# A change to a kernel

A Trainium2 kernel in raw Bass. Each change is traced through the code before it is run; then its result is given, and at the end why.

## The inputs

From the reference program:

~~~python
D_MODEL = 1024
BATCH = 1
SEQ = 512
DEPTH = 2
HEAD_DIM = 64
GROUP_HEADS = 4
GROUP_WIDTH = GROUP_HEADS * HEAD_DIM
N_GROUPS = 4
D_MIX = N_GROUPS * GROUP_WIDTH
NSA_HEADS = GROUP_HEADS
GDN_HEADS = GROUP_HEADS
MLSTM_HEADS = GROUP_HEADS
CMP_STRIDE = 16
CMP_BLOCK = 2 * CMP_STRIDE
CMP_HIDDEN = 256
SLC_BLOCK = 64
N_SLC = 16
N_LOCAL_SLC = 2
WINDOW = 512
Q_BLOCK = 128
FORCE = 1e6
N_BUCKETS = 32
MAX_DISTANCE = 128
SC_WIDTH = 3
GDN_CONV = 4
GDN_CHUNK = 64
MLSTM_CHUNK = 64
D_FF = 2816
N_SUBLAYERS = 3
EPS = 1e-6
D_IN = sum(s for _, s in IN_LAYOUT)
D_MIX_2 = D_MODEL
D_SGU = D_MIX_2 // 2
SGU_GROUPS = 4
SGU_GROUP_DIM = D_SGU // SGU_GROUPS
CHUNK = 128
D_ATTN = D_MIX_2 - D_SGU
N_HEADS = 4
HEAD_DIM_2 = D_ATTN // N_HEADS // 2
V_HEAD_DIM = 2 * HEAD_DIM_2
ROT_DIM = HEAD_DIM_2 // 4
ROPE_THETA = 500000.0
CONV_WIDTH = 3
D_IN_2 = 2 * D_SGU + 3 * D_ATTN
_first_inputs = second_inputs
_narrow_inputs = second_inputs
_drawn_inputs = setup_inputs
def setup_inputs(seed=0):
    out = dict(first_inputs(seed))
    for name, value in second_inputs(seed + 1).items():
        if name != "x":
            out[name + "_2"] = value
    return out
def setup_inputs(seed=0):
    import zlib
    import numpy as np
    out = dict(_drawn_inputs(seed))
    spreads = {}
    factors = {'q_norm_g': 8.0,
     'k_norm_g': 8.0,
     'gdn_norm_g': 8.0,
     'mlstm_norm_g': 8.0,
     'mix_norm_g': 2.828,
     'lambda_q1_2': 4.917,
     'lambda_k1_2': 3.483}
    for name, (base, spread) in spreads.items():
        noise = np.random.default_rng([zlib.crc32(name.encode()), seed]).standard_normal(out[name].shape)
        drawn = base * np.exp(spread * noise) if base else spread * noise
        out[name] = jnp.asarray(drawn.astype(out[name].dtype))
    for name, factor in factors.items():
        out[name] = (out[name] * factor).astype(out[name].dtype)
    return out
~~~

## The kernel

This version passes the check below. Parts that the changes do not touch are left out, as marked.

~~~python
from contextlib import ExitStack
import numpy as np
import concourse.bass as bass
from concourse import mybir
F32 = mybir.dt.float32
F32R = mybir.dt.float32r
I32 = mybir.dt.int32
ALU = mybir.AluOpType
ACT = mybir.ActivationFunctionType
AX = mybir.AxisListType
P = 128
T = 512
TT = T // P
D = 1024
KT = D // P
L = 2
FF = 2816
FT = FF // P
KH = FT // 2
EPS = 1e-6
NMOD = 9 * KT
N_NEXT = 3 * KT
ADA1 = 5 * KT // 2
ADA2 = 4 * KT // 2
U_UP1 = 0
# ... lines 26 to 33 left out
C_NORM = 0
C_ADAB = C_NORM + 3 * KT
# ... lines 36 to 46 left out
C_POS = C_SMA + 1
C_END1 = C_POS + 16
# ... lines 49 to 71 left out
H = 4
HD = 64
NB = 32
# ... lines 75 to 91 left out
    at = {}
# ... lines 93 to 161 left out
    at = {}
# ... lines 163 to 187 left out
X_ID, X_ONE, X_BO, X_CM, X_CMT, X_SA, X_CS, X_SG, X_EPS = 0, P, 2 * P, 3 * P, 4 * P, 5 * P, 5 * P + 4, 5 * P + 32, 5 * P + 33
# ... lines 189 to 194 left out
X_END = X_I2 + 32
WARM = 4
# ... lines 197 to 202 stand in the diff
    "h_hi": 24, "h_lo": 24, "mixc_in0": 16, "mixc_in1": 16, "mixc_in2": 16, "mixc_in3": 16, "pm": 30, "cv": 24,
# ... lines 204 to 314 left out
def build(nc, a, out):
    ctx = ExitStack()
    with ctx:
# ... lines 318 to 320 left out
        def place(name, shape, dt=F32, at=None):
            size = 4 * int(np.prod(shape[1:]))
            if at is None:
                at = top[0]
                top[0] += (size + 31) // 32 * 32
            return nc.alloc_sbuf_tensor_at(name, shape, dt, offset=at)
        TB = 4 * T
        o_h = base + KT * TB
        o_g = o_h + 2 * KT * TB
        xT = place("xT", [P, KT, T])
# ... lines 331 to 342 left out
        sumsq = place("sumsq", [P, T])
        sqt = place("sqt", [P, T])
        rstd = place("rstd", [P, T])
        xn = place("xn", [P, 2, T])
        hf = place("hf", [P, 2, T])
# ... lines 348 to 350 left out
        cst = place("cst", [P, X_END])
        pars = [place(f"par{i}", [P, max(C_END1, E_END)]) for i in range(2)]
        par = pars[0]
        mod = place("mod", [P, NMOD + N_NEXT])
        modA = place("modA", [P, 3 * KT])
# ... lines 356 to 359 left out
        bm = place("bm", [P, H, T])
        o_cst_end["cb"] = top[0]
        cb = place("cb", [P, TT, H, 32])
        tab = place("tab", [NB + 1, H])
        assert top[0] <= nc.sbuf_usable_end - 64, top[0] - nc.sbuf_usable_end
# ... lines 365 to 383 stand in the diff
        w2v = pmv("w2v", 33.25, [P, 2, HD])
# ... lines 385 to 478 left out
        ident = cst[:, X_ID:X_ID + P]
        ones = cst[:, X_ONE:X_ONE + P]
# ... lines 481 to 487 left out
        bank = [ctx.enter_context(nc.psum_tensor(f"bank{i}", [P, 512], F32)) for i in range(8)]
        def col(c, n=1):
            return par[:, c:c + n]
        def bc(ap, shape):
            return ap.broadcast_to(shape)
        S = Names()
        layer_sems = []
        names = {}
        def sem(name, layered=True):
            s = ctx.enter_context(nc.semaphore(name))
            if layered:
                layer_sems.append(s)
                names[s.num] = name
            return s
        S.const_in = sem("const_in", False)
        S.x_in = sem("x_in", False)
        S.x_turned = sem("x_turned", False)
        S.x_copied = sem("x_copied", False)
        S.tab_in = sem("tab_in", False)
        S.tab_set = sem("tab_set", False)
        S.bias_ps = sem("bias_ps", False)
        S.bias_sb = sem("bias_sb", False)
        S.bias_out = sem("bias_out", False)
        S.skew_in = sem("skew_in", False)
        S.bm_ps = sem("bm_ps", False)
        S.bm_set = sem("bm_set", False)
        S.cb_set = sem("cb_set", False)
        S.fin = sem("fin", False)
        S.stored0 = sem("stored0", False)
        S.stored1 = sem("stored1", False)
        S.pos_in = sem("pos_in", False)
        S.trig_v = sem("trig_v", False)
        S.trig_a = sem("trig_a", False)
        S.flat = sem("flat", False)
        S.t_hi = sem("t_hi", False)
        S.t_lo = sem("t_lo", False)
        S.cond = sem("cond", False)
# ... lines 525 to 530 stand in the diff
        S.w_hi = sem("w_hi")
        S.w_lo = sem("w_lo")
        S.w_used = sem("w_used")
        S.sil = sem("sil")
        S.g_mul = sem("g_mul")
        S.g_hi = sem("g_hi")
        S.g_lo = sem("g_lo")
        S.x_new = sem("x_new")
        S.x_half = sem("x_half")
        S.par_in = sem("par_in", False)
        S.ada_in0 = sem("ada_in0")
        S.ada_in1 = sem("ada_in1")
        S.ada_in2 = sem("ada_in2")
        S.ada_in3 = sem("ada_in3")
        S.ada_sum = sem("ada_sum")
        S.ada_done = sem("ada_done")
        S.mod_set = sem("mod_set")
        S.pool = sem("pool")
        S.sumsq = sem("sumsq")
        S.ms = sem("ms")
        S.ln = sem("ln")
        S.rstd = sem("rstd")
        S.last_sq = sem("last_sq")
        S.hf_a = sem("hf_a")
        S.hf = sem("hf")
        S.h_hi_a = sem("h_hi_a")
        S.h_hi = sem("h_hi")
        S.h_lo = sem("h_lo")
        S.mixc_in0 = sem("mixc_in0")
        S.mixc_in1 = sem("mixc_in1")
        S.mixc_in2 = sem("mixc_in2")
        S.mixc_in3 = sem("mixc_in3")
        S.pm = sem("pm")
        S.cv = sem("cv")
        S.conv_silu = sem("conv_silu")
        S.g_sig = sem("g_sig")
        S.sm_v = sem("sm_v")
        S.sm_a = sem("sm_a")
        S.ar_ps = sem("ar_ps")
        S.colp = sem("colp")
        S.b_pool = sem("b_pool")
        S.b_cv = sem("b_cv")
        S.b_ss = sem("b_ss")
        S.b_rs = sem("b_rs")
        S.n_sq = sem("n_sq")
        S.n_ss = sem("n_ss")
        S.n_rs = sem("n_rs")
        S.n_out = sem("n_out")
        S.d_nmp = sem("d_nmp")
        S.d_nm = sem("d_nm")
        S.d_vt = sem("d_vt")
        S.d_vd = sem("d_vd")
        S.d_one = sem("d_one")
        S.d_s = sem("d_s")
        S.d_wd = sem("d_wd")
        S.d_wt = sem("d_wt")
        S.d_nd = sem("d_nd")
        S.d_post = sem("d_post")
        S.d_sv = sem("d_sv")
        S.o_sq = sem("o_sq")
        S.o_v = sem("o_v")
        S.o_rs = sem("o_rs")
        S.o_t = sem("o_t")
        S.c_kt = sem("c_kt")
        S.c_v1 = sem("c_v1")
        S.c_vt = sem("c_vt")
        S.c_a = sem("c_a")
        S.c_bp = sem("c_bp")
        S.c_gp = sem("c_gp")
        S.c_grp = sem("c_grp")
        S.c_v2 = sem("c_v2")
        S.c_kk = sem("c_kk")
        S.c_kq = sem("c_kq")
        S.c_qd = sem("c_qd")
        S.c_xt = sem("c_xt")
        S.c_nk = sem("c_nk")
        S.c_z = sem("c_z")
        S.c_zc = sem("c_zc")
        S.c_xz = sem("c_xz")
        S.c_xu = sem("c_xu")
        S.c_zp = sem("c_zp")
        S.c_pu = sem("c_pu")
        S.c_u = sem("c_u")
        S.c_uc = sem("c_uc")
        S.c_w = sem("c_w")
        S.c_wc = sem("c_wc")
        S.c_wp = sem("c_wp")
        S.c_vn = sem("c_vn")
        S.c_o = sem("c_o")
        S.c_od = sem("c_od")
        S.c_sp = sem("c_sp")
        S.c_st = sem("c_st")
        S.a_x2 = sem("a_x2")
        S.a_x2h = sem("a_x2h")
        S.a_x2l = sem("a_x2l")
        S.a_v = sem("a_v")
        S.a_hid = sem("a_hid")
        S.a_v6 = sem("a_v6")
        S.a_yc = sem("a_yc")
        S.a_he = sem("a_he")
        S.a_kc = sem("a_kc")
        S.a_kcs = sem("a_kcs")
        S.a_kcr = sem("a_kcr")
        S.a_vt = sem("a_vt")
        S.a_cl = sem("a_cl")
        S.a_cv = sem("a_cv")
        S.a_ce = sem("a_ce")
        S.a_ct = sem("a_ct")
        S.a_ctc = sem("a_ctc")
        S.a_co = sem("a_co")
        S.a_s = sem("a_s")
        S.a_l = sem("a_l")
        S.a_nm = sem("a_nm")
        S.a_e = sem("a_e")
        S.a_t = sem("a_t")
        S.a_tc = sem("a_tc")
        S.a_pv = sem("a_pv")
        S.a_yv = sem("a_yv")
        S.y_hi = sem("y_hi")
        S.y_lo = sem("y_lo")
        S.w_in = [S.w_in0, S.w_in1]
        S.ws_in = S.ada_in0
        S.bs_in = S.ada_in1
        S.ws_set = S.b_pool
        S.lam_v = S.b_cv
        S.lam_ps = S.b_ss
        S.lam_e = S.b_rs
        S.gelu = S.conv_silu
        S.rot_ps = S.c_kt
        S.rot_cos = S.c_qd
        S.rot_sin = S.c_v1
        S.rot_x = S.c_v2
        S.va_t = S.d_vt
        S.va_sb = S.d_vd
        S.vg_t = S.c_vt
        S.vg_sb = S.c_a
        S.mixed = S.c_u
        S.mix_b = S.c_uc
        S.mix_y = S.c_w
        S.s_ps = S.a_s
        S.s_max = S.a_l
        S.s_neg = S.a_nm
        S.s_exp = S.a_e
        S.s_small = S.a_v
        S.s_diff = S.a_cv
        S.s_t = S.a_t
        S.s_tsb = S.a_tc
        S.s_val = S.a_pv
        S.s_y = S.a_yv
# ... lines 680 to 686 stand in the diff
        base = {}
        def begin(l):
            nonlocal par
            par = pars[l % 2]
            for s in layer_sems:
                base[s.num] = min(l, L) * FIRST_COUNTS.get(names[s.num], 0) + max(l - L, 0) * SECOND_COUNTS.get(names[s.num], 0)
        def at(s, n):
            return base[s.num] + n
        block = ctx.enter_context(nc.Block())
# ... lines 696 to 721 stand in the diff
                sp.dma_start(wR[n][:, 0:tiles, :], src).then_inc(S.w_in[n], 16)
# ... lines 723 to 726 left out
            def stream(ubase, count, w, l, tiles, third=False):
# ... lines 728 to 731 left out
                with sp.Fori(2 if third else 0, count // 2) as i:
                    for n in range(2):
                        unit(ubase + 2 * i + n, w[l, 2 * i + n], tiles, n)
            def stream_ada(ubase, w, aw, l, norm, turns, done):
                def tiles(t, parity, wait=True):
                    if wait:
                        sp.wait_ge(S.ada_done, at(S.ada_done, done + t - 1))
# ... lines 739 to 765 stand in the diff
                    for i in range(2):
                        unit(U_IN + 2 * n + i, a["w_mix"][l, 2 * n + i], KT, i)
# ... lines 768 to 808 left out
        def _(act):
            def hi(u, count, tiles, n, first=False):
                act.wait_ge(S.w_in[n], at(S.w_in[n], 16 * count))
                if not first:
                    act.wait_ge(S.w_used, at(S.w_used, u - 1))
                act.activation(wH[n][:, 0:tiles, :], wR[n][:, 0:tiles, :], ACT.Copy).then_inc(S.w_hi, 1)
            def hi_third(u):
                act.wait_ge(S.w_in[0], at(S.w_in[0], 16 * (u // 2 + 1)))
                act.activation(third[0][:, :, :], wR[0][:, 0:KT, :], ACT.Copy).then_inc(S.w_hi, 1)
            def seam_third(u):
                log_exp()
                act.wait_ge(S.w_in[0], at(S.w_in[0], 16 * (u // 2 + 1)))
# ... lines 821 to 827 stand in the diff
                    act.wait_ge(S.w_used, at(S.w_used, ubase + 2 * i + 1))
                    if later(at(S.g_mul, gbase + i)):
                        act.wait_ge(S.g_mul, at(S.g_mul, gbase + i))
                    act.activation(sil[:, :], bank[0][:, :], ACT.Silu).then_inc(S.sil, 1)
# ... lines 832 to 837 stand in the diff
            def plain(ubase, pairs, tiles, next_tiles, ahead=0, between=None):
                if ahead:
                    hi_ahead(ubase, 0, 1, tiles)
                with act.Fori(ahead, pairs - 1) as i:
# ... lines 842 to 856 left out
            def last_norm(n):
                for e, c in enumerate(HALVES):
                    act.wait_ge(S.ms, at(S.ms, 2 * n + e + 1))
                    inverse_root(rstd[:, c], bank[MS_BANK[e]][:, 0:W2], 1.0 / D, eps, S.rstd)
            def norm(n, sub, start=False):
                last_norm(n)
                for e, c in enumerate(HALVES):
                    if e:
                        act.wait_ge(S.hf, at(S.hf, KT * n + 1))
                    else:
                        act.wait_ge(S.hf_a, at(S.hf_a, n + 1))
                    act.activation(hH[:, 0, c], hf[:, 0, c], ACT.Identity,
                                   bias=mod[:, 3 * sub * KT:3 * sub * KT + 1]).then_inc(S.h_hi if e else S.h_hi_a, 1)
                for k in range(1, KT):
# ... lines 871 to 879 stand in the diff
            def inverse_root(dst, src, scale, bias, out):
# ... lines 881 to 989 left out
            def mix_c():
# ... lines 991 to 1020 left out
                for t in range(TT):
                    act.wait_ge(S.c_o, at(S.c_o, t + 1))
                    act.activation(OD[:, t, :], bank[5 + t % 2][:, 0:H * HD], ACT.Copy).then_inc(S.c_od, 1)
# ... lines 1024 to 1027 left out
            def mix_out():
# ... lines 1029 to 1031 left out
                for k, tile in enumerate(Y_TILES):
# ... lines 1033 to 1048 stand in the diff
                norm(1, 1)
# ... lines 1050 to 1137 left out
            def up2(ubase, next_tiles):
# ... lines 1139 to 1142 left out
                def turn(i, tiles):
                    if later(i):
                        hi_ahead(ubase, i, 0, tiles)
                    act.wait_ge(S.w_used, at(S.w_used, ubase + 2 * i + 1))
                    act.wait_ge(S.g_mul, at(S.g_mul, i))
                    last_tap(i, 0)
                    act.wait_ge(S.f_conv, at(S.f_conv, 4 * i + 2))
                    act.activation(sil[:, :], xn[:, 0, :], ACT.Silu).then_inc(S.sil, 1)
                    act.wait_ge(S.w_used, at(S.w_used, ubase + 2 * i + 2))
                    last_tap(i, 1)
                    hi_ahead(ubase, i, 1, tiles)
# ... lines 1154 to 1177 left out
            last_norm(0)
# ... lines 1179 to 1215 stand in the diff
                                  ALU.subtract).then_inc(S.w_lo, 1)
            def lo(u, tiles, n):
# ... lines 1218 to 1224 stand in the diff
                        dve.wait_ge(S.ada_in[s], at(S.ada_in[s], 8 * (done + i - parity) + 16))
                        dots(adaw[s][:, :], acc[:, parity, j:j + 1]).then_inc(S.ada_sum, 1)
                    dve.wait_ge(S.ada_sum, at(S.ada_sum, 2 * (done + i) + 2))
                    dve.tensor_copy(mod[:, bass.ds(N_NEXT + 2 * (done + i), 2)], acc[:, parity, :]).then_inc(S.ada_done, 1)
                def turn(i, tiles):
                    if later(i):
                        lo(ubase + 2 * i + 2, tiles, 0)
                    dve.wait_ge(S.sil, at(S.sil, gbase + i + 1))
                    dve.wait_ge(S.w_used, at(S.w_used, ubase + 2 * i + 2))
                    dve.tensor_tensor(gf[:, :], bank[1][:, :], sil[:, :], ALU.mult).then_inc(S.g_mul, 1)
                    dve.wait_ge(S.g_mul, at(S.g_mul, gbase + i + 1))
                    dve.tensor_copy(gH[:, i, :], gf[:, :]).then_inc(S.g_hi, 1)
                    dve.wait_ge(S.g_hi, at(S.g_hi, gbase + i + 1))
                    dve.tensor_tensor(gL[:, i, :], gf[:, :], gH[:, i, :].bitcast(F32), ALU.subtract).then_inc(S.g_lo, 1)
                    lo(ubase + 2 * i + 3, tiles, 1)
# ... lines 1240 to 1246 stand in the diff
                dve.wait_ge(S.ada_done, at(S.ada_done, done + turns))
                with dve.Fori(turns, FT - 1) as i:
                    turn(i, KT)
                turn(FT - 1, next_tiles)
            def add_to_x(m, b, sub):
                dve.scalar_tensor_tensor(xT[:, m, :], bank[b][:, :], gate[:, bass.ds(sub * KT + m, 1)],
                                         xT[:, m, :], ALU.mult, ALU.add).then_inc(S.x_new, 1)
            def add_last(b, sub):
                for e, c in enumerate(HALVES):
                    dve.scalar_tensor_tensor(xT[:, KT - 1, c], bank[b][:, c], gate[:, sub * KT + KT - 1:sub * KT + KT],
                                             xT[:, KT - 1, c], ALU.mult, ALU.add).then_inc(S.x_new if e else S.x_half, 1)
# ... lines 1258 to 1287 left out
            def project_in(ubase, count, bcol, next_tiles):
                def turn(i, tiles):
                    for n in range(2):
                        if n or later(i):
                            lo(ubase + 2 * i + n + 2, tiles, n)
                        dve.wait_ge(S.w_used, at(S.w_used, ubase + 2 * i + n + 1))
                        if bcol is None:
                            dve.tensor_copy(pm[:, 2 * i + n, :], bank[n][:, :]).then_inc(S.pm, 1)
                        else:
                            dve.tensor_scalar(pm[:, 2 * i + n, :], bank[n][:, :], par[:, bass.ds(bcol + 2 * i + n, 1)], None,
                                              ALU.add).then_inc(S.pm, 1)
# ... lines 1299 to 1302 left out
            def project_out(ubase, sub, next_tiles, ahead=None):
                def turn(i):
                    for n in range(2):
                        if n or later(i):
                            lo(ubase + 2 * i + n + 2, KT, n)
                        dve.wait_ge(S.w_used, at(S.w_used, ubase + 2 * i + n + 1))
                        add_to_x(2 * i + n, n, sub)
# ... lines 1310 to 1320 left out
            def norm(n, sub, start=False):
# ... lines 1322 to 1334 left out
                low(0, HALVES[1]).then_inc(S.h_lo, 1)
                for k in range(1, KT + 1):
                    if k < KT:
                        if k >= 2:
                            dve.wait_ge(S.h_lo, at(S.h_lo, KT * n + k - 1))
                        high(k)
# ... lines 1341 to 1349 stand in the diff
                if d == 0:
                    dve.tensor_scalar(dst, src, col(wcol + taps - 1), None, ALU.mult).then_inc(sem, 1)
# ... lines 1352 to 1405 left out
            def compressed_keys():
                dve.wait_ge(S.a_kcr, at(S.a_kcr, 1))
                for e in range(2):
                    r = slice(e * HD, (e + 1) * HD)
# ... lines 1410 to 1415 stand in the diff
                dve.wait_ge(S.a_cv, at(S.a_cv, 1))
# ... lines 1417 to 1508 left out
            def logits_a(n, h):
# ... lines 1510 to 1515 stand in the diff
                    dve.wait_ge(S.a_s, at(S.a_s, 4 * n + h + 1))
                    dve.tensor_tensor_reduce(LL[b][:, h, 0:w], bank[2 + h % 2][:, 0:w], bm[:, h, 384 - P * i:384 - P * i + w],
# ... lines 1518 to 1636 left out
            def mix_c():
# ... lines 1638 to 1729 left out
                for j in range(2):
                    y = pm[:, PB_B + j, :]
                    dve.scalar_tensor_tensor(y, y, col(C_MIXB + j), bank[2][:, :], ALU.mult, ALU.mult).then_inc(S.n_out, 1)
# ... lines 1733 to 1740 left out
            def scaled(s, done):
                dve.scalar_tensor_tensor(modA[:, s * KT:(s + 1) * KT], mod[:, (3 * s + 1) * KT:(3 * s + 2) * KT], 1.0,
                                         col(C_NORM + s * KT, KT), ALU.add, ALU.mult).then_inc(S.mod_set, 1)
# ... lines 1744 to 1749 stand in the diff
            def prepare1(l):
                begin(l)
                dve.wait_ge(S.par_in, 16 * (l + 1))
                dve.tensor_tensor(mod[:, 0:N_NEXT], mod[:, NMOD:NMOD + N_NEXT], col(C_ADAB, N_NEXT), ALU.add).then_inc(S.mod_set, 1)
                dve.wait_ge(S.mod_set, at(S.mod_set, 1))
                scaled(0, 1)
            def prepare2(l):
                begin(L + l)
                dve.wait_ge(S.par_in, 16 * (L + l + 1))
                dve.tensor_copy(modA[:, 0:2 * KT], par[:, E_NORM:E_NORM + 2 * KT]).then_inc(S.mod_set, 1)
                if l == 0:
                    dve.memset(mod[:, 0:4 * KT], 0.0)
                    dve.memset(gate[:, 0:2 * KT], 1.0).then_inc(S.flat, 1)
                    dve.wait_ge(S.flat, 1)
# ... lines 1764 to 1772 stand in the diff
                norm(1, 1)
# ... lines 1774 to 1780 left out
                dve.tensor_tensor(mod[:, c], mod[:, c], par[:, C_ADAB + 8 * KT:C_ADAB + NMOD], ALU.add).then_inc(S.mod_set, 1)
                dve.wait_ge(S.mod_set, at(S.mod_set, 8))
# ... lines 1783 to 1947 left out
            def up2(ubase, next_tiles):
# ... lines 1949 to 1955 left out
                def turn(i, tiles):
                    if later(i):
                        lo(ubase + 2 * i + 2, tiles, 0)
                    taps(i, 0)
                    taps(i, 1)
                    dve.wait_ge(S.sil, at(S.sil, i + 1))
                    dve.tensor_tensor(gf[:, :], xn[:, 1, :], sil[:, :], ALU.mult).then_inc(S.g_mul, 1)
                    lo(ubase + 2 * i + 3, tiles, 1)
                    dve.wait_ge(S.g_mul, at(S.g_mul, i + 1))
                    dve.tensor_copy(gH[:, i, :], gf[:, :]).then_inc(S.g_hi, 1)
                    dve.wait_ge(S.g_hi, at(S.g_hi, i + 1))
                    dve.tensor_tensor(gL[:, i, :], gf[:, :], gH[:, i, :].bitcast(F32), ALU.subtract).then_inc(S.g_lo, 1)
# ... lines 1968 to 1987 left out
            for k in range(KT):
                dve.scalar_tensor_tensor(xT[:, k, :], xT[:, k, :], e_fin[:, k:k + 1], rstd[:, :], ALU.mult,
                                         ALU.mult).then_inc(S.x_new, 1)
            for t in range(TT):
                for k in range(KT):
                    n = t * KT + k
                    dve.wait_ge(S.x_turned, KT + n + 1)
# ... lines 1995 to 2006 stand in the diff
                        pool.wait_ge(S.pool, at(S.pool, c + 2 * m))
                        pool.tensor_tensor(sumsq[:, :], sumsq[:, :], rstd[:, :], ALU.add).then_inc(S.pool, 1)
                        pool.wait_ge(S.pool, at(S.pool, c + 2 * m + 1))
                pool.sem_inc(S.sumsq, 1)
# ... lines 2011 to 2048 left out
            def mix_c():
# ... lines 2050 to 2062 left out
                pool.wait_ge(S.c_a, at(S.c_a, n_c_seg(TT * H)))
# ... lines 2064 to 2073 stand in the diff
                mix_c()
                head_out(2, S.c_od, TT)
                square_sum(KT, 2)
# ... lines 2077 to 2109 left out
        def _(pe):
            pe.wait_ge(S.const_in, 32)
            pe.wait_ge(S.x_in, 16)
            for k in range(KT):
                for t in range(TT):
                    mm = pe.transpose(bank[k][:, t * P:(t + 1) * P], xin[:, t, k * P:(k + 1) * P], ident)
                mm.then_inc(S.x_turned, 1)
            pe.wait_ge(S.tab_in, 64)
            pe.wait_ge(S.x_copied, KT)
            pe.matmul(bank[0][0:H, :], tab[:, :], OHR[:, 0:512], start=True, stop=True)
            pe.matmul(bank[1][0:H, 0:P], tab[:, :], OHR[:, 512:640], start=True, stop=True)
# ... lines 2121 to 2132 stand in the diff
                        pe.wait_ge(ready[0], at(ready[0], ready[1] + k + 1))
# ... lines 2134 to 2138 left out
            def first_two(u, ready):
                pe.wait_ge(S.w_lo, at(S.w_lo, u + 2))
                for k in range(KT):
                    pe.wait_ge(ready[0], at(ready[0], ready[1] + k + 1))
# ... lines 2143 to 2148 left out
            def products_third(o):
                for k in range(KT):
                    pe.matmul(o, third[0][:, k, :], hH[:, k, :], start=k == 0, stop=False)
# ... lines 2152 to 2158 stand in the diff
                    if third:
                        products_third(bank[0][:, :])
                    else:
                        products(bank[0][:, :], 0, KT, hH, hL, 0, True, True)
                    pe.wait_ge(S.w_lo, at(S.w_lo, ubase + 2 * i + 2))
                    pe.wait_ge(S.g_mul, at(S.g_mul, gbase + i))
# ... lines 2165 to 2170 stand in the diff
            def down(ubase, xbase, gdone):
                def tile(m, b):
                    for n in range(2):
                        pe.wait_ge(S.w_lo, at(S.w_lo, ubase + 2 * m + n + 1))
                        if isinstance(m, int) and m == 0:
                            pe.wait_ge(S.g_lo, at(S.g_lo, gdone - (0 if n else KH)))
                        if n == 0 and later(at(S.x_new, xbase + m - 1)):
                            pe.wait_ge(S.x_new, at(S.x_new, xbase + m - 1))
# ... lines 2179 to 2184 left out
            def project(ubase, pairs, out_sem, obase, ready):
                def turn(i, third=False):
                    for n in range(2):
                        pe.wait_ge(S.w_lo, at(S.w_lo, ubase + 2 * i + n + 1))
                        pe.wait_ge(out_sem, at(out_sem, obase + 2 * i + n - 1))
                        if third and n == 0:
                            products_third(bank[n][:, :])
                        else:
                            products(bank[n][:, :], n, KT, hH, hL, 0, True, True)
                first_two(ubase, ready)
                turn(1, True)
# ... lines 2196 to 2201 stand in the diff
            def mean_square(n, seam=True):
                pe.wait_ge(S.sumsq, at(S.sumsq, n + 1))
                for e, c in enumerate(HALVES):
                    pe.matmul(bank[MS_BANK[e]][:, 0:W2], ones, sumsq[:, c], start=True, stop=False)
                for e, c in enumerate(HALVES):
                    pe.wait_ge(S.last_sq, at(S.last_sq, 2 * n + e + 1))
# ... lines 2208 to 2215 stand in the diff
                    pe.matmul(o, wL[n][:, k, :], hH[:, k, :], start=False, stop=False)
# ... lines 2217 to 2489 left out
            def mix_c_scan():
# ... lines 2491 to 2508 left out
                for t in range(TT):
# ... lines 2510 to 2530 left out
                    if t == 0:
                        head_out(1, YA, 0)
                        for j in range(2):
                            pe.wait_ge(S.b_pool, at(S.b_pool, n_b_sq(j + 1)))
                            mm = pe.matmul(bank[2][:, :], ones, pm[:, PB_C + j, :], start=j == 0, stop=j == 1)
# ... lines 2536 to 2544 stand in the diff
                mix_c_scan()
                project(U_OUT, KT // 2, S.x_new, KT, (S.y_lo, 0))
                mean_square(2)
                up(U_UP2, FT, (S.h_lo, 2 * KT))
# ... lines 2549 to 2650 left out
            def up2(ubase, ready):
                def turn(i, third=False):
                    for half in range(2):
                        pe.wait_ge(S.w_lo, at(S.w_lo, ubase + 2 * i + half + 1))
                        pe.wait_ge(S.f_conv, at(S.f_conv, 4 * i - 2 + 2 * half))
                        if third and half == 0:
                            products_third(bank[half][:, :])
                        else:
                            products(bank[half][:, :], half, KT, hH, hL, 0, True, True)
# ... lines 2660 to 2749 left out
def layout(inputs):
# ... lines 2751 to 2772 left out
    first = ada[:, 0:N_NEXT]
# ... lines 2774 to 2813 left out
~~~

## The check

Each version is built for the chip and then run in the instruction-level simulator with its race detector on. The run must end, and the outputs must be finite and agree with the reference within bounds. A version can fail by a data race, a semaphore race, a deadlock, NaN or inf, wrong values, a read of memory that it has not written, or a refusal by the build. The simulator fills memory that was never written with NaN and refuses most reads of bytes that still belong to an earlier tile.

## Change 1, to the kernel above

~~~diff
--- before.py
+++ after.py
@@ -197,6 +197,7 @@
 W2 = T // 2
 HALVES = (slice(0, W2), slice(W2, T))
 MS_BANK = (6, 5)
+ADA_PARTS = ((0, 4), (4, 8), (8, 14), (14, 16))
 FIRST_COUNTS = {"w_in0": 1328, "w_in1": 1328, "w_hi": 166, "w_lo": 166, "w_used": 166, "sil": 44, "g_mul": 44, "g_hi": 44,
     "g_lo": 44, "x_new": 24, "ada_in0": 288, "ada_in1": 288, "ada_in2": 288, "ada_in3": 288, "ada_sum": 72,
     "ada_done": 36, "mod_set": 9, "pool": 39, "sumsq": 3, "ms": 6, "ln": 19, "rstd": 6, "last_sq": 6, "hf": 24,
@@ -365,19 +366,21 @@
         pm = place("pm", [P, 2 * FT, T], at=o_g)
         ht = place("ht", [P, 2 * KT, T], at=o_h)
         xin = place("xin", [P, TT, D], at=o_g + 13 * TB)
-        ada0 = [place(f"ada0{j}", [P, KT, D], at=at) for j, at in enumerate((o_g + 28 * TB, o_h, o_g + 28 * TB))]
+        ada0 = [place(f"ada0{j}", [P, KT, D], at=at) for j, at in enumerate((o_g + 28 * TB, o_h))]
+        adag = [place("adag0", [P, KT - 1, D], at=o_g + 28 * TB), place("adag1", [P, 1, D], at=o_g + 10 * TB)]
         adaw = [place(f"adaw{j}", [P, D], at=at)
                 for j, at in enumerate((o_misc - 4 * TB, o_misc - 2 * TB, o_g + 20 * TB, o_g + 42 * TB))]
         def pmv(name, tile, shape, dt=F32):
             return place(name, shape, dt, at=o_g + int(tile * TB))
         def htv(name, tile, shape, dt=F32):
             return place(name, shape, dt, at=o_h + int(tile * TB))
-        OHR = pmv("ohr", 0, [NB + 1, 640])
-        OHF = pmv("ohf", 2, [NB + 1, 1056])
-        FLIP = pmv("flip", 5, [P, P])
-        SKEW = pmv("skew", 6, [P, H, T])
-        CROW = pmv("crow", 10, [H, 1056])
-        CSKEW = pmv("cskew", 21, [P, H, 896])
+        OHR = pmv("ohr", 5, [NB + 1, 640])
+        OHF = pmv("ohf", 6.25, [NB + 1, 1056])
+        FLIP = pmv("flip", 9, [P, P])
+        SKEW = pmv("skew", 5, [P, H, T])
+        BROW = pmv("brow", 9.25, [H, 640])
+        CROW = pmv("crow", 10.5, [H, 1056])
+        CSKEW = pmv("cskew", 13, [P, H, 896])
         LM = pmv("LM", 30, [P, 7, P])
         RS = pmv("RS", 31.75, [P, T])
         w2k = pmv("w2k", 32.75, [P, 2, P])
@@ -525,6 +528,10 @@
         S.ada0_in0 = sem("ada0_in0", False)
         S.ada0_in1 = sem("ada0_in1", False)
         S.ada0_in2 = sem("ada0_in2", False)
+        S.ada0_in3 = sem("ada0_in3", False)
+        S.gate_in = sem("gate_in", False)
+        S.sq0 = sem("sq0", False)
+        S.sq0_used = sem("sq0_used", False)
         S.ada0_done = sem("ada0_done", False)
         S.w_in0 = sem("w_in0")
         S.w_in1 = sem("w_in1")
@@ -680,7 +687,7 @@
         S.f_tap = S.c_z
         S.f_conv = S.c_xu
         S.ada_in = [S.ada_in0, S.ada_in1, S.ada_in2, S.ada_in3]
-        S.ada0_in = [S.ada0_in0, S.ada0_in1, S.ada0_in2]
+        S.ada0_in = [S.ada0_in0, S.ada0_in1, S.ada0_in2, S.ada0_in3]
         S.stored = [S.stored0, S.stored1]
         bias_dram = nc.dram_tensor("bias_by_distance", (H, 640), F32, kind="Internal").ap()
         cbias_dram = nc.dram_tensor("bias_by_distance_up", (H, 1056), F32, kind="Internal").ap()
@@ -696,26 +703,19 @@
         @block.sync
         def _(sp):
             sp.dma_start(cst[:, :], a["cst"]).then_inc(S.const_in, 16)
+            sp.dma_start(xin[:, :, :], a["x"].rearrange("(t p) d -> p t d", p=P)).then_inc(S.x_in, 16)
             sp.dma_start(cond[:, :], bc(a["c"], [P, D])).then_inc(S.const_in, 16)
-            sp.dma_start(xin[:, :, :], a["x"].rearrange("(t p) d -> p t d", p=P)).then_inc(S.x_in, 16)
             sp.wait_ge(S.tab_set, 1)
             sp.dma_start(tab[0:NB, :], a["t5_table"]).then_inc(S.tab_in, 16)
             sp.dma_start(OHR[:, :], a["c_ohr"]).then_inc(S.tab_in, 16)
             sp.dma_start(OHF[:, :], a["c_ohf"]).then_inc(S.tab_in, 16)
             sp.dma_start(FLIP[:, :], a["c_flip"]).then_inc(S.tab_in, 16)
-            sp.dma_start(ada0[0][:, :, :], a["ada_first"][:, 0:KT]).then_inc(S.ada0_in[0], 16)
-            sp.wait_ge(S.bias_sb, 1)
-            sp.dma_start(bias_dram, hf[0:H, :, :].rearrange("p a b -> p (a b)")[:, 0:640]).then_inc(S.bias_out, 16)
-            sp.dma_start(cbias_dram, CROW[:, :]).then_inc(S.bias_out, 16)
-            sp.wait_ge(S.bias_out, 32)
-            sp.dma_start(SKEW[:, :, :], bass.AP(bias_dram.tensor, 0, [[1, P], [640, H], [1, T]])).then_inc(S.skew_in, 16)
-            sp.dma_start(CSKEW[:, :, :], bass.AP(cbias_dram.tensor, 0, [[1, P], [1056, H], [1, 896]])).then_inc(S.skew_in, 16)
-            sp.dma_start(ada0[1][:, :, :], a["ada_first"][:, KT:2 * KT]).then_inc(S.ada0_in[1], 16)
-            sp.wait_ge(S.ada0_done, 1)
-            sp.dma_start(ada0[2][:, :, :], a["ada_first"][:, 2 * KT:3 * KT]).then_inc(S.ada0_in[2], 16)
-            sp.wait_ge(S.bm_set, H)
-            sp.wait_ge(S.cb_set, 1)
-            sp.wait_ge(S.x_turned, KT)
+            def ada_part(c):
+                t0, t1 = ADA_PARTS[c]
+                j = t0 // KT
+                sp.dma_start(ada0[j][:, t0 - j * KT:t1 - j * KT, :], a["ada_first"][:, t0:t1]).then_inc(S.ada0_in[c], 16)
+            for c in range(3):
+                ada_part(c)
             def unit(u, src, tiles, n, first=False):
                 if not first:
                     sp.wait_ge(S.w_lo, at(S.w_lo, u - 1))
@@ -739,27 +739,42 @@
                     for j in range(2):
                         s = 2 * parity + j
                         sp.dma_start(adaw[s][:, :], aw[l, 2 * t + j]).then_inc(S.ada_in[s], 16)
+                start = ubase == 0 and l == 0
                 for n in range(2):
-                    unit(ubase + n, w[l, n], KT, n, ubase == 0 and l == 0)
+                    unit(ubase + n, w[l, n], KT, n, start)
+                if start:
+                    sp.dma_start(par[:, 0:C_END1], a["par1"][l]).then_inc(S.par_in, 16)
+                    ada_part(3)
+                    sp.wait_ge(S.bias_sb, 1)
+                    sp.dma_start(bias_dram, BROW[:, :]).then_inc(S.bias_out, 16)
+                    sp.dma_start(cbias_dram, CROW[:, :]).then_inc(S.bias_out, 16)
                 def turn(t, parity, ada):
                     for n in range(2):
                         unit(ubase + 2 * t + n, w[l, 2 * t + n], KT, n)
                     if ada:
                         tiles(t, parity)
                 turn(1, 1, False)
+                if start:
+                    sp.wait_ge(S.bias_out, 32)
+                    sp.wait_ge(S.x_turned, KT)
+                    sp.dma_start(SKEW[:, :, :], bass.AP(bias_dram.tensor, 0, [[1, P], [640, H], [1, T]])).then_inc(S.skew_in, 16)
+                    sp.dma_start(CSKEW[:, :, :], bass.AP(cbias_dram.tensor, 0, [[1, P], [1056, H], [1, 896]])).then_inc(S.skew_in, 16)
                 sp.wait_ge(S.h_lo, at(S.h_lo, KT * (norm + 1)))
                 if ubase or l:
                     third_split()
                 tiles(0, 0, False)
                 tiles(1, 1, False)
-                with sp.Fori(1, turns // 2) as i:
+                if start:
+                    turn(2, 0, True)
+                    sp.dma_start(adag[0][:, :, :], a["ada_first"][:, 2 * KT:3 * KT - 1]).then_inc(S.gate_in, 16)
+                    sp.dma_start(adag[1][:, :, :], a["ada_first"][:, 3 * KT - 1:3 * KT]).then_inc(S.gate_in, 16)
+                    turn(3, 1, True)
+                with sp.Fori(2 if start else 1, turns // 2) as i:
                     for e in range(2):
                         turn(2 * i + e, e, True)
                 with sp.Fori(turns, FT) as i:
                     turn(i, 0, False)
             def layer1(l):
-                if l == 0:
-                    sp.dma_start(par[:, 0:C_END1], a["par1"][l]).then_inc(S.par_in, 16)
                 stream_ada(U_UP1, a["ffn1_w13"], a["ada_w1"], l, 0, ADA1, 0)
                 stream(U_DN1, 2 * KT, a["ffn1_w2"], l, KH)
                 for n in range(2):
@@ -821,7 +836,7 @@
                 act.activation(third[0][:, :, :], wR[0][:, 0:KT, :], ACT.Copy).then_inc(S.t_hi, 1)
             def hi_ahead(ubase, i, n, tiles):
                 hi(ubase + 2 * i + n + 2, ubase // 2 + i + 2, tiles, n)
-            def up(ubase, gbase, next_tiles):
+            def up(ubase, gbase, next_tiles, between=None):
                 def turn(i, tiles):
                     if later(i):
                         hi_ahead(ubase, i, 0, tiles)
@@ -832,6 +847,8 @@
                     hi_ahead(ubase, i, 1, tiles)
                 act.preload_act_table(ACT.Silu)
                 turn(0, KT)
+                if between:
+                    between()
                 with act.Fori(1, FT - 1) as i:
                     turn(i, KT)
                 turn(FT - 1, next_tiles)
@@ -871,9 +888,6 @@
                     act.wait_ge(S.hf, at(S.hf, KT * n + k + 1))
                     act.activation(hH[:, k, :], hf[:, k % 2, :], ACT.Identity,
                                    bias=mod[:, 3 * sub * KT + k:3 * sub * KT + k + 1]).then_inc(S.h_hi, 1)
-                    if start and k == 2:
-                        for b in range(2):
-                            hi(b, 1, KT, b, True)
                 if start:
                     hi_third(2)
             logs = [0]
@@ -1033,16 +1047,38 @@
                     act.activation(hH[:, k, :], pm[:, tile, :], ACT.Copy).then_inc(S.y_hi, 1)
             act.wait_ge(S.const_in, 32)
             act.activation(cond[:, :], cond[:, :], ACT.Silu).then_inc(S.cond, 1)
-            act.wait_ge(S.x_copied, KT)
-            act.activation(sqt[:, :], xT[:, KT - 1, :], ACT.Square).then_inc(S.last_sq, 2)
+            for k in range(KT):
+                act.wait_ge(S.x_turned, k + 1)
+                act.activation(xT[:, k, :], bank[k][:, :], ACT.Copy).then_inc(S.x_copied, 1)
+            for k in range(KT):
+                if k >= 2:
+                    act.wait_ge(S.sq0_used, k - 1)
+                act.wait_ge(S.x_copied, k + 1)
+                mm = act.activation((sumsq, sqt)[k % 2][:, :], xT[:, k, :], ACT.Square)
+                if k < KT - 1:
+                    mm.then_inc(S.sq0, 1)
+                else:
+                    mm.then_inc(S.last_sq, 2)
+            act.wait_ge(S.bias_ps, 1)
+            act.activation(BROW[:, 0:512], bank[0][0:H, :], ACT.Copy)
+            act.activation(BROW[:, 512:640], bank[1][0:H, 0:P], ACT.Copy)
+            for b, c, w in ((2, 0, 512), (3, 512, 512), (4, 1024, 32)):
+                mm = act.activation(CROW[:, c:c + w], bank[b][0:H, 0:w], ACT.Copy)
+            mm.then_inc(S.bias_sb, 1)
             log_exp()
+            for b in range(2):
+                hi(b, 1, KT, b, True)
+            def bias_tables():
+                for h in range(H):
+                    act.wait_ge(S.bm_ps, h + 1)
+                    act.activation(bm[:, h, :], bank[4 + h][:, :], ACT.Copy).then_inc(S.bm_set, 1)
             def layer1(l):
                 logs[0] = 0
                 if l:
                     seam_third(2)
                     last_square(0, 0)
                 norm(0, 0, l == 0)
-                up(U_UP1, 0, KH)
+                up(U_UP1, 0, KH, None if l else bias_tables)
                 plain(U_DN1, KT, KH, KT)
                 seam_third(U_IN + 2)
                 last_square(1, KT)
@@ -1179,37 +1215,18 @@
         @block.vector
         def _(dve):
             dve.memset(tab[:, :], MASKED).then_inc(S.tab_set, 1)
-            for k in range(KT):
-                dve.wait_ge(S.x_turned, k + 1)
-                dve.tensor_copy(xT[:, k, :], bank[k][:, :]).then_inc(S.x_copied, 1)
             def dots(w, dst):
                 return dve.tensor_tensor_reduce(w, w, cond[:, :], 1.0, 0.0, ALU.mult, ALU.add, dst)
             dve.wait_ge(S.cond, 1)
-            def first(j):
-                dve.wait_ge(S.ada0_in[j], 16)
-                for t in range(KT):
-                    mm = dots(ada0[j][:, t, :], mod[:, NMOD + j * KT + t:NMOD + j * KT + t + 1])
+            def first(c):
+                dve.wait_ge(S.ada0_in[c], 16)
+                for t in range(*ADA_PARTS[c]):
+                    mm = dots(ada0[t // KT][:, t % KT, :], mod[:, NMOD + t:NMOD + t + 1])
                 mm.then_inc(S.ada0_done, 1)
-            dve.wait_ge(S.bias_ps, 1)
-            brow = hf[0:H, :, :].rearrange("p a b -> p (a b)")
-            dve.tensor_copy(brow[:, 0:512], bank[0][0:H, :])
-            dve.tensor_copy(brow[:, 512:640], bank[1][0:H, 0:P])
-            for b, c, w in ((2, 0, 512), (3, 512, 512), (4, 1024, 32)):
-                mm = dve.tensor_copy(CROW[:, c:c + w], bank[b][0:H, 0:w])
-            mm.then_inc(S.bias_sb, 1)
-            first(0)
-            dve.wait_ge(S.skew_in, 32)
-            sk = CSKEW[:, :, :].rearrange("p h (c s) -> p c h s", s=16)
-            for n in range(32):
-                c = 31 - n
-                mm = dve.tensor_copy(cb[:, :, :, n], sk[:, c:c + 8 * TT - 7:8, :, 0])
-            mm.then_inc(S.cb_set, 1)
-            for h in range(H):
-                dve.wait_ge(S.bm_ps, h + 1)
-                dve.tensor_copy(bm[:, h, :], bank[4 + h][:, :]).then_inc(S.bm_set, 1)
-            first(1)
-            first(2)
-            dve.wait_ge(S.ada0_done, 3)
+            def first_gate(t):
+                mm = dots((adag[0][:, t, :] if t < KT - 1 else adag[1][:, 0, :]), mod[:, NMOD + 2 * KT + t:NMOD + 2 * KT + t + 1])
+                if t == KT - 1:
+                    mm.then_inc(S.ada0_done, 1)
             def lo_third(u):
                 dve.wait_ge(S.w_hi, at(S.w_hi, u + 1))
                 dve.tensor_tensor(third[1][:, :, :], wR[0][:, 0:KT, :], third[0][:, :, :].bitcast(F32),
@@ -1218,7 +1235,7 @@
                 dve.wait_ge(S.w_hi, at(S.w_hi, u + 1))
                 dve.tensor_tensor(wL[n][:, 0:tiles, :], wR[n][:, 0:tiles, :], wH[n][:, 0:tiles, :].bitcast(F32),
                                   ALU.subtract).then_inc(S.w_lo, 1)
-            def up(ubase, gbase, next_tiles, turns, done):
+            def up(ubase, gbase, next_tiles, turns, done, start=False):
                 def columns(i, parity):
                     for j in range(2):
                         s = 2 * parity + j
@@ -1240,7 +1257,22 @@
                 for e in range(2):
                     turn(e, KT)
                     columns(e, e)
-                with dve.Fori(1, turns // 2) as i:
+                if start:
+                    dve.wait_ge(S.gate_in, 32)
+                    for e in range(4):
+                        turn(2 + e, KT)
+                        columns(2 + e, e % 2)
+                        first_gate(2 * e)
+                        first_gate(2 * e + 1)
+                    dve.wait_ge(S.ada0_done, 5)
+                    c = slice(2 * KT, 3 * KT)
+                    dve.tensor_tensor(mod[:, c], mod[:, NMOD + 2 * KT:NMOD + 3 * KT], par[:, C_ADAB + 2 * KT:C_ADAB + 3 * KT],
+                                      ALU.add).then_inc(S.ada0_done, 1)
+                    dve.wait_ge(S.ada0_done, 6)
+                    set_gate(0)
+                    dve.wait_ge(S.mod_set, at(S.mod_set, 3))
+                    dve.wait_ge(S.cb_set, 1)
+                with dve.Fori(3 if start else 1, turns // 2) as i:
                     for e in range(2):
                         turn(2 * i + e, KT)
                         columns(2 * i + e, e)
@@ -1341,9 +1373,6 @@
                     if k > 1:
                         dve.wait_ge(S.h_hi, at(S.h_hi, KT * n + k))
                         low(k - 1).then_inc(S.h_lo, 1)
-                    if start and k == 2:
-                        for b in range(2):
-                            lo(b, KT, b)
                 if start:
                     lo_third(2)
             def conv(dst, src, wcol, taps, sem, n, d):
@@ -1410,6 +1439,7 @@
                     mm = dve.scalar_tensor_tensor(KCB[r, e, :], KCF[r, :], par[r, C_KG:C_KG + 1], KCQ[r, :], ALU.mult, ALU.mult)
                 mm.then_inc(S.a_v, 1)
             def compressed_max():
+                dve.wait_ge(S.cb_set, 1)
                 dve.wait_ge(S.a_cl, at(S.a_cl, 1))
                 dve.tensor_tensor(LC[:, :, :, :], bank[5][:, :].rearrange("p (t h n) -> p t h n", t=TT, h=H), cb[:, :, :, :],
                                   ALU.add).then_inc(S.a_cv, 1)
@@ -1510,6 +1540,8 @@
                 i, b = n // 2, n % 2
                 if n < 2 * TT:
                     w = (i + 1) * P
+                    if n == 0 and h == 0:
+                        dve.wait_ge(S.bm_set, H)
                     if n >= 2 and h == 0:
                         dve.wait_ge(S.a_t, at(S.a_t, 4 * (n - 1)))
                         dve.wait_ge(S.a_e, at(S.a_e, 4 * (n - 1)))
@@ -1744,6 +1776,20 @@
                 if s < 2:
                     set_gate(s)
                 dve.wait_ge(S.mod_set, at(S.mod_set, done + (2 if s < 2 else 1)))
+            def prepare_start():
+                begin(0)
+                for c in range(3):
+                    first(c)
+                for b in range(2):
+                    lo(b, KT, b)
+                dve.wait_ge(S.par_in, 16)
+                first(3)
+                dve.wait_ge(S.ada0_done, 4)
+                dve.tensor_tensor(mod[:, 0:2 * KT], mod[:, NMOD:NMOD + 2 * KT], col(C_ADAB, 2 * KT), ALU.add).then_inc(S.mod_set, 1)
+                dve.wait_ge(S.mod_set, at(S.mod_set, 1))
+                dve.scalar_tensor_tensor(modA[:, 0:KT], mod[:, KT:2 * KT], 1.0, col(C_NORM, KT), ALU.add,
+                                         ALU.mult).then_inc(S.mod_set, 1)
+                dve.wait_ge(S.mod_set, at(S.mod_set, 2))
             def set_gate(s):
                 dve.tensor_scalar(gate[:, s * KT:(s + 1) * KT], mod[:, (3 * s + 2) * KT:(3 * s + 3) * KT],
                                   1.0 if s == 1 else 0.5, None, ALU.mult).then_inc(S.mod_set, 1)
@@ -1764,9 +1810,9 @@
                 dve.wait_ge(S.mod_set, at(S.mod_set, 1))
             def layer1(l):
                 if l == 0:
-                    prepare1(0)
+                    prepare_start()
                 norm(0, 0, l == 0)
-                up(U_UP1, 0, KH, ADA1, 0)
+                up(U_UP1, 0, KH, ADA1, 0, l == 0)
                 c = slice(N_NEXT, 8 * KT)
                 dve.tensor_tensor(mod[:, c], mod[:, c], par[:, C_ADAB + N_NEXT:C_ADAB + 8 * KT], ALU.add).then_inc(S.mod_set, 1)
                 down(U_DN1, 0, KT, lambda: scaled(1, 4))
@@ -1995,12 +2041,10 @@
                     dve.tensor_copy(xin[:, t, k * P:(k + 1) * P], bank[n % 4][:, 0:P]).then_inc(S.fin, 1)
         @block.gpsimd
         def _(pool):
-            pool.wait_ge(S.x_copied, KT)
             def square_sum(xbase, n):
                 c = (2 * KT - 3) * n
                 for m in range(KT - 1):
-                    if xbase is not None:
-                        pool.wait_ge(S.x_new, at(S.x_new, xbase + m + 1))
+                    pool.wait_ge(S.x_new, at(S.x_new, xbase + m + 1))
                     dst = rstd if m else sumsq
                     pool.tensor_tensor(dst[:, :], xT[:, m, :], xT[:, m, :], ALU.mult).then_inc(S.pool, 1)
                     if m:
@@ -2064,10 +2108,21 @@
                 pool.wait_ge(S.c_v2, at(S.c_v2, n_c_nn(H)))
                 for k in range(1, 7):
                     level(k)
+            def compressed_bias():
+                pool.wait_ge(S.skew_in, 32)
+                sk = CSKEW[:, :, :].rearrange("p h (c s) -> p c h s", s=16)
+                for n in range(32):
+                    c = 31 - n
+                    mm = pool.tensor_copy(cb[:, :, :, n], sk[:, c:c + 8 * TT - 7:8, :, 0])
+                mm.then_inc(S.cb_set, 1)
             def layer1(l):
-                square_sum(-KT if l else None, 0)
                 if l:
+                    square_sum(-KT, 0)
                     lo_third()
+                else:
+                    pool.sem_inc(S.pool, 2 * KT - 3)
+                    pool.sem_inc(S.sumsq, 1)
+                    compressed_bias()
                 square_sum(0, 1)
                 lo_third()
                 mixers_in()
@@ -2121,12 +2176,22 @@
             for b, c, w in ((2, 0, 512), (3, 512, 512), (4, 1024, 32)):
                 mm = pe.matmul(bank[b][0:H, 0:w], tab[:, :], OHF[:, c:c + w], start=True, stop=True)
             mm.then_inc(S.bias_ps, 1)
-            pe.wait_ge(S.skew_in, 32)
-            pe.wait_ge(S.bias_sb, 1)
-            for h in range(H):
-                pe.matmul(bank[4 + h][:, :], FLIP[:, :], SKEW[:, h, :], start=True, stop=True).then_inc(S.bm_ps, 1)
-            pe.wait_ge(S.bm_set, H)
-            pe.wait_ge(S.cb_set, 1)
+            buf = (sumsq, sqt)
+            for k in range(KT):
+                if k < KT - 1:
+                    pe.wait_ge(S.sq0, k + 1)
+                else:
+                    pe.wait_ge(S.last_sq, 2)
+                for e, c in enumerate(HALVES):
+                    mm = pe.matmul(bank[MS_BANK[e]][:, 0:W2], ones, buf[k % 2][:, c], start=k == 0, stop=k == KT - 1)
+                    if k == KT - 1:
+                        mm.then_inc(S.ms, 1)
+                if k < KT - 1:
+                    mm.then_inc(S.sq0_used, 1)
+            def bias_tables():
+                pe.wait_ge(S.skew_in, 32)
+                for h in range(H):
+                    pe.matmul(bank[4 + h][:, :], FLIP[:, :], SKEW[:, h, :], start=True, stop=True).then_inc(S.bm_ps, 1)
             def products(o, n, tiles, rH, rL, k0, start, stop, ready=None):
                 for k in range(tiles):
                     if ready:
@@ -2152,7 +2217,7 @@
                     pe.matmul(o, third[1][:, k, :], hH[:, k, :], start=False, stop=False)
                     mm = pe.matmul(o, third[0][:, k, :], hL[:, k, :], start=False, stop=k == KT - 1)
                 mm.then_inc(S.w_used, 1)
-            def up(ubase, gbase, ready):
+            def up(ubase, gbase, ready, between=None):
                 def turn(i, third=False):
                     pe.wait_ge(S.w_lo, at(S.w_lo, ubase + 2 * i + 1))
                     pe.wait_ge(S.sil, at(S.sil, gbase + i))
@@ -2165,6 +2230,8 @@
                     products(bank[1][:, :], 1, KT, hH, hL, 0, True, True)
                 first_two(ubase, ready)
                 third_ready()
+                if between:
+                    between()
                 turn(1, True)
                 with pe.Fori(2, FT) as i:
                     turn(i)
@@ -2196,6 +2263,9 @@
                 with pe.Fori(2, pairs) as i:
                     turn(i)
             thirds = [0]
+            def warm(count):
+                for _ in range(count):
+                    pe.matmul(bank[7][:, 0:2 * P], ident, cst[:, 0:2 * P], start=True, stop=True)
             def third_ready():
                 if thirds[0]:
                     pe.wait_ge(S.t_lo, thirds[0])
@@ -2208,8 +2278,7 @@
                     pe.matmul(bank[MS_BANK[e]][:, 0:W2], ones, sqt[:, c], start=False, stop=True).then_inc(S.ms, 1)
                 if seam:
                     thirds[0] += 1
-                    for _ in range(WARM):
-                        pe.matmul(bank[7][:, 0:2 * P], ident, cst[:, 0:2 * P], start=True, stop=True)
+                    warm(WARM)
             def quarter(o, n, q):
                 for k in range(2 * q, 2 * q + 2):
                     pe.matmul(o, wH[n][:, k, :], hH[:, k, :], start=k == 0, stop=False)
@@ -2536,9 +2605,15 @@
                         mm.then_inc(S.b_ss, 1)
                 head_out(2)
             def layer1(l):
-                mean_square(0, l > 0)
-                up(U_UP1, 0, (S.h_lo, 0))
+                if l:
+                    mean_square(0)
+                else:
+                    pe.wait_ge(S.mod_set, at(S.mod_set, 2))
+                    warm(3)
+                up(U_UP1, 0, (S.h_lo, 0), None if l else bias_tables)
                 down(U_DN1, 0, FT)
+                if l == 0:
+                    pe.wait_ge(S.bm_set, H)
                 mean_square(1)
                 mixers_in((S.h_lo, KT))
                 mix_c()
~~~

### Trace

**Step 1. The hunks in order.**
- ADA_PARTS splits the 16 first adaLN tiles into 4, 4, 6 and 2.
- `ada0` loses its third buffer. `adag0` (tiles 28 to 42 of o_g) and `adag1` (10 to 12) appear. OHR, OHF, FLIP, SKEW, BROW, CROW and CSKEW move.
- New semaphores: ada0_in3, gate_in, sq0, sq0_used.
- Sync: x is loaded earlier. Bias stores and skew loads move into `stream_ada`, and gate tiles load after turn 2.
- Scalar: `up` takes `between`. `hi(0)` and `hi(1)` leave `norm`. The prologue gains the xT copies, squares, BROW/CROW and the two `hi` calls. `bias_tables` copies banks 4 to 7.
- Vector: the prologue shrinks. `first(c)`, `first_gate`, `prepare_start` and a longer start of `up` come in, and `lo(0)`, `lo(1)` move.
- Pool: `square_sum` for the first norm becomes `sem_inc`s, and `compressed_bias` fills cb.
- PE: squares are summed into banks 6 and 5. `bias_tables` runs inside `up`, and `warm` is factored out.

**Step 2. Do the new places collide?** One unit is 2048 bytes. OHR spans 5 to 6.25, OHF 6.25 to 8.3125, FLIP 9 to 9.25, BROW 9.25 to 10.5, CROW 10.5 to 12.5625, xin 13 to 21, CSKEW 13 to 20, SKEW 5 to 9. SKEW overlies OHR and OHF, but its DMA follows `sp.wait_ge(S.bias_out, 32)`, which rests on bias_sb and so on bias_ps. CSKEW overlies xin, which `sp.wait_ge(S.x_turned, KT)` covers. adag1 overlies BROW and CROW, whose stores finished at bias_out 32. adag0 ends at 42, where adaw3 begins.

**Step 3. Do the gate tiles survive the g writes?** The placement of gH and gL is left out. If they are the halves of the 44 tiles, turn 5 writes units 5 and 27, and turn 6 writes 6 and 28. All eight `first_gate` calls finish by turn 5, and ada0_done 5 is waited on before turn 6. SKEW is read by PE before PE's own turn 1, so turn 5 on Vector is later. CSKEW from unit 13 is held by `dve.wait_ge(S.cb_set, 1)`. Under that placement nothing collides.

**Step 4. Squares and PSUM.** At k=0 and 1 Scalar fills sumsq and sqt. At k=2 it waits for sq0_used 1, and at k=7 for sq0_used 6, so tile 5 has been read. PE waits for sq0 from 1 to 7 and then last_sq 2. The group in bank 6 starts at k=0 and stops at k=7, and bank 5 likewise, with `mm.then_inc(S.ms, 1)` twice. Banks 5 and 6 were emptied under x_copied 8. Banks 0 to 4 hold the bias rows and are disjoint. Scalar reads of PSUM with fp32 output into SBUF are legal.

**Step 5. Counts.** A `square_sum` makes 7 products and 6 sums, 13 increments, which is `2 * KT - 3`; FIRST_COUNTS holds 39 for three. sumsq gets its 1, last_sq its 2, ms its 2. mod_set gets two in `prepare_start` and the third from `set_gate(0)`, matching the old three. The ada loop waits at i=2 for 8*2+16 = 32, at i=3 for 32, and at i=4 for 48. Sync loads turns 2 and 3 by hand and loops from 2; Vector does turns 2 to 5 and loops from 3. Both end at 20.

**Step 6. What is the base of each wait in a prologue?** A layered wait is built by `at(s, n)`, which returns `base[s.num] + n`. `base` is one Python dictionary shared by all engine functions and set only by `begin(l)`. Vector's new `prepare_start` opens with `begin(0)`. PE's prologue uses bare numbers (`S.last_sq, 2`). Sync's first two units pass `first`, which skips the w_lo wait. Scalar remains: between `log_exp()` and `def layer1` it now executes

`for b in range(2): hi(b, 1, KT, b, True)`

and `hi` opens with `act.wait_ge(S.w_in[n], at(S.w_in[n], 16 * count))`. Only the w_used wait is skipped by `first`; the w_in wait is not.

**Step 7. Does a printed line set the base before it?** The Scalar body from `act.wait_ge(S.const_in, 32)` to `def layer1(l)` is shown whole in the hunk and has no `begin`. In the earlier code these calls sat in `norm`, reached through `layer1(0)`, after the base for layer 0 was set. Scalar's `layer1` has no `begin` either, so the unseen driver sets it, later than this loop. The diff adds no `begin(0)` on Scalar.

**Step 8. Which value is left?** Sync is defined first and walks its layers before Scalar's function is built. Its last `begin` is for a second-kind layer, L + 1 = 3, or beyond. Then `min(l, L) * 1328` gives 2656 for w_in0, plus at least one SECOND_COUNTS term. The wait becomes w_in0 ≥ 2672 plus that term, instead of ≥ 16. Were the functions built in an order with `base` still empty, the lookup would be a KeyError. Could a left-out line at the end of Sync call `begin(0)`? No printed line does; the deciding driver lines are left out.

**Step 9. Follow it at run time.** Unit 0 raises w_in0 to 16. Scalar stands at its wait before w_hi 1. Vector finishes `first(0)` to `first(2)`, then `lo(0)` waits for w_hi 1. Sync passes bias_sb, which came before the loop, and then unit 2 waits for w_lo 1, which only Vector's `lo(0)` gives. w_in0 therefore stays at 16 and cannot approach 2672. PE waits for mod_set 2, which is behind Vector's `lo`. Pool fills cb at most, because the skew DMAs follow Sync's stalled unit. All engines stand.

**Step 10. Remaining places.** With a correct base the order would close: Vector's `lo(0)` needs `hi(0)`, whose inputs are loaded without waiting. The PE write of banks 4 to 7 follows `first_two`, hence the norm reads of 5 and 6. Scalar's copies precede its turn 1, and `pe.wait_ge(S.bm_set, H)` protects banks 5 and 6 before `mean_square(1)`. Vector's bm read has its own bm_set wait, and cb its cb_set wait.

**Step 11. Weighing.** The one fault found is Scalar's layered wait evaluated before its own `begin(0)`. It would be met on every schedule in the prologue, before any output is stored. The forecast is a deadlock. The remaining doubt is an unseen line that resets the base to layer 0.

Verdict before the run: it deadlocks (chance of passing: 22 in 100).

### Result

The version deadlocked.

~~~text
DeadlockException: Deadlock detected!
simulate(): machine quiescent with 43 timeline(s) still parked — deadlock:
  core 0 I-1308: parked on SemWait { wait: SyncWait { sync_type: semaphore, id: 131, ant_name: Some("w_in0"), wait_mode: sem_ge_imm, wait_value: Some(3376), wait_reg: None }, receive_overhead_ns: 8 }
  core 0 I-240: parked on SemWait { wait: SyncWait { sync_type: semaphore, id: 134, ant_name: Some("w_lo"), wait_mode: sem_ge_imm, wait_value: Some(1), wait_reg: None }, receive_overhead_ns: 0 }
  core 0 I-3768: parked on SemWait { wait: SyncWait { sync_type: semaphore, id: 133, ant_name: Some("w_hi"), wait_mode: sem_ge_imm, wait_value: Some(1), wait_reg: None }, receive_overhead_ns: 7 }
[cut]
~~~

## Trying a fix

Steps 6 to 9 found this fault. The wait for w_in0 at 3376 is 2656 + 704 + 16: Scalar's hi(0) on Sync's leftover base. The waits for w_hi 1 and w_lo 1 follow behind it; the rest is cut. Scalar needs begin(0) before its two hi calls.

~~~diff
--- before.py
+++ after.py
@@ -1067,4 +1067,5 @@
             mm.then_inc(S.bias_sb, 1)
             log_exp()
+            begin(0)
             for b in range(2):
                 hi(b, 1, KT, b, True)
~~~

With begin(0) both waits become 16, which units 0 and 1 supply without waiting, so w_hi, w_lo and then unit 2 can proceed. The driver likely sets the same base again for layer 0, so no count moves. What remains is a second fault that the deadlock hid: the places of third, gH and gL are left out, and the bias tables now live into the first norm. The printed counts and orders close, so passing is the likelier result. Chance of passing: 80 in 100.

The patched version passed the check.

The run confirms that one `begin(0)` on Scalar ends the deadlock and that the check then passes; it was not run on a chip. The patch cures the fault, adds no wait and gives up no part of the change. No printed line shows another place to mend. The split with 704 and the words "Sync's leftover base" rest on left-out lines, SECOND_COUNTS and the driver. The untouched hunks were not tested one by one. The try speaks of a second fault that the deadlock hid; that was only a doubt, and the run met no such fault.

## Why change 1 failed

The rule comes from the code: a layered wait means its count plus the base that holds at the moment the wait is built. Before the change both `hi` calls stood in `norm`, reached through `layer1(0)` with that base set. The value is an immediate in the program, and the Trainium skill's "Debugging Trainium Hangs" lists unsatisfiable semaphore waits as a cause of hangs. A chip would hang too (not run).

The trace in hindsight. The forecast was right. Steps 6 to 8 decided it: `hi` keeps its w_in wait, Scalar calls it before any printed `begin`, and the leftover base puts the wait out of reach, as step 8's formula allows.

Step 1 lists BROW among the places that move, but BROW is new: the earlier code kept that row in `hf`. Step 9 says "Pool fills cb at most", which is false. `compressed_bias` first waits for `S.skew_in` 32, and both skew DMAs stand behind Sync's stalled unit 2, so Pool copies nothing.

Step 3 assumed the left-out placement of gH and gL. Steps 7 and 8 relied on left-out driver lines. The result settles the doubt in step 11: no unseen line reset the base. The patched version passes with only `begin(0)` added, so the simulator met no fault in the placement, but that settles nothing about the chip.

To carry over. When a call whose waits add a build-time base is moved from a layer body into an engine's prologue, check that the base in force where the call is built is the one its waits mean. If this engine has not set it yet, work out the value left by the engine function built earlier. A "first" flag may skip only one of the helper's waits.
